# A change to a kernel

A Trainium2 kernel in raw Bass. Each change is traced through the code before it is run; then its result is given, and at the end why.

## The inputs

From the reference program:

~~~python
D_MODEL = 1024
BATCH = 1
SEQ = 512
DEPTH = 1
DEC_BATCH = 8
DEC_SEQ = 1
PAST_LEN = 512
PAGE_SIZE = 128
H_DIFF = 4
DH_DIFF = 64
H_DSA = 8
DH_DSA = 64
H_IDX = 8
DH_IDX = 64
TOPK_MAX = 256
N_GROUPS = 4
EXPERTS_PER_GROUP = 8
N_EXPERTS = N_GROUPS * EXPERTS_PER_GROUP
D_EXPERT = 512
TOP_K_EXPERTS = 2
ROPE_THETA = 10000.0
EPS = 1e-6
Q_BLOCK = 128
DSA_Q_BLOCK = 64
W_DIFF = H_DIFF * 2 * DH_DIFF
W_DSA = H_DSA * DH_DSA
W_IDX_Q = H_IDX * DH_IDX
SPLIT_SIZES = (W_DIFF, W_DIFF, W_DIFF, W_DSA, W_DSA, W_DSA, W_IDX_Q, DH_IDX, H_IDX, D_MODEL, D_MODEL)
P_TOTAL = 3 * W_DIFF + 3 * W_DSA + W_IDX_Q + DH_IDX + H_IDX + 2 * D_MODEL
kernel_name = 'diffattn_dsa_hiermoe_step'
~~~

The reference program's inputs, by name, type and shape:

~~~text
x_prompt: float32 [1, 512, 1024]
x_sample: float32 [8, 1, 1024]
cache_diff_k: float32 [1, 40, 128, 4, 2, 64]
cache_diff_v: float32 [1, 40, 128, 4, 128]
cache_dsa_k: float32 [1, 40, 128, 8, 64]
cache_dsa_v: float32 [1, 40, 128, 8, 64]
cache_idx_k: float32 [1, 40, 128, 64]
page_table: int32 [8, 4]
g_mix: float32 [1, 1024]
w_in: float32 [1, 1024, 5704]
g_q_diff: float32 [1, 64]
g_k_diff: float32 [1, 64]
lam_q1: float32 [1, 64]
lam_k1: float32 [1, 64]
lam_q2: float32 [1, 64]
lam_k2: float32 [1, 64]
g_subln: float32 [1, 128]
g_q_dsa: float32 [1, 64]
g_k_dsa: float32 [1, 64]
w_o_diff: float32 [1, 512, 1024]
w_o_dsa: float32 [1, 512, 1024]
w_out: float32 [1, 1024, 1024]
g_ffn: float32 [1, 1024]
w_group: float32 [1, 1024, 4]
w_router: float32 [1, 1024, 32]
w_gate: float32 [1, 32, 1024, 512]
w_up: float32 [1, 32, 1024, 512]
w_down: float32 [1, 32, 512, 1024]
~~~

## The kernel

This version passes the check below. Parts that the changes do not touch are left out, as marked.

~~~python
import concourse.bass as bass
from concourse import mybir
from contextlib import ExitStack
import numpy as np
F32, I32 = mybir.dt.float32, mybir.dt.int32
ALU = mybir.AluOpType
ACT = mybir.ActivationFunctionType
AX = mybir.AxisListType
D = 1024
KD = D // 128
SEQ, NS = 512, 8
NT = SEQ // 128
TILES = NT + 1
TOK = SEQ + NS
ROWS = [128] * NT + [NS]
H, DH = 8, 64
W = H * DH
# ... lines 18 to 25 left out
NE = NG * EG
DE = 512
CAP = 64
NX = 2 * TOK // CAP
NBLK = NE + NX
# ... lines 31 to 66 left out
class Chain:
    def __init__(self, eng, sem):
        self.eng, self.sem, self.n = eng, sem, 0
    def __call__(self, ins):
        self.n += 1
        ins.then_inc(self.sem, 1)
        self.eng.wait_ge(self.sem, self.n)
def bcast(ap, n, axis):
    shape = list(ap.shape)
    return ap.unsqueeze(axis).to_broadcast(shape[:axis] + [n] + shape[axis:])
ORDER = ["qi", "kw", "ks", "qs", "vs", "kd", "qd", "vd"]
UNITS = [(k, i) for k in ORDER for i in range(TILES)]
# ... lines 79 to 116 left out
def project(nc, io, s):
    U = len(UNITS)
    with ExitStack() as ctx:
        sb = lambda n, sh, dt=F32: ctx.enter_context(nc.sbuf_tensor("p_" + n, sh, dt))
        ps = lambda n, sh: ctx.enter_context(nc.psum_tensor("p_" + n, sh, F32))
        sem = lambda n: s.next_sems.append(nc.alloc_semaphore("p_" + n)) or s.next_sems[-1]
        sq = sb("sq", [128, 2, W])
        ms, rs = sb("ms", [128, 2, H]), sb("rs", [128, 2, H])
# ... lines 125 to 144 left out
        (proj, z_free, squared, ms_ready, rs_ready, y_ready, turned, turn_out, pool_chain, chain, x_ready, x_free, relu_done, relu_used,
         wi_ready, ptab_in, pages_in, kTi_ready, ss_ready, samp, blk0, zs_ready, newk_ready, tb_ready) = map(sem, (
             "proj z_free squared ms_ready rs_ready y_ready turned turn_out pool_chain chain x_ready x_free relu_done "
             "relu_used wi_ready ptab_in pages_in kTi_ready ss_ready samp blk0 zs_ready newk_ready tb_ready").split())
        stored = [sem(f"stored{n}") for n in range(ROWS_KEPT)]
        lams_in, lam_sum, lam_exp, q_stored = map(sem, "lams_in lam_sum lam_exp q_stored".split())
        consts_in, more_in, x_sq, scales, x_scaled, x_turned, evicted, gains_in, tables_made, more_consts = map(
            sem, "consts_in more_in x_sq scales x_scaled x_turned evicted gains_in tables_made more_consts".split())
        x_in = [sem(f"x_in{n}") for n in range(3)]
        x_arrived = [(x_in[0], 16), (x_in[1], 16)] + [(x_in[2], 32)] * (TILES - 2)
        msx, rsx = sb("msx", [128, TILES]), sb("rsx", [128, TILES])
        xn = s.T["kd"][:].rearrange("p j t -> p (j t)").rearrange("p (a d) -> p a d", a=2)
        junk = sq[:].rearrange("p a w -> p (a w)")
        x_bank = [tp, xs, tp, xs, xs]
# ... lines 159 to 165 stand in the diff
        extras = {prompt_units[n // 2]: IDX_STEPS[n:n + 2] for n in range(0, len(IDX_STEPS), 2)}
        y_of = {}
        slot_stores = [0] * ROWS_KEPT
# ... lines 169 to 180 left out
        def take_rows(i):
            p = ROWS[i]
            nc.vector.wait_ge(more_in, 16)
            for h in range(2):
                nc.vector.wait_ge(x_turned, 2 * i + h + 1)
                nc.vector.tensor_tensor(s.xT[:, 4 * h:4 * h + 4, 128 * i:128 * i + p],
                                        x_bank[i][h][:].rearrange("p (j t) -> p j t", j=4)[:, :, 0:p],
                                        bcast(s.gmix[:, 4 * h:4 * h + 4], p, 2), ALU.mult).then_inc(evicted, 1)
# ... lines 189 to 200 left out
        def fold_gains(g):
            nc.vector.wait_ge(gains_in, 80)
            for e in range(2):
                nc.vector.tensor_tensor(s.rg[:, g, e], s.rope[:, e], bcast(s.gains[:, g, :], TILES, 1), ALU.mult).then_inc(tables_made, 1)
# ... lines 205 to 209 left out
        def _(sp):
            sp.dma_start(s.x[:, 0, :], io["x_prompt"][0, 0:128, :]).then_inc(x_in[0], 16)
            sp.dma_start(s.c[:, C_MH:C_END], io["consts"][:, C_MH:C_END]).then_inc(consts_in, 16)
            sp.dma_start(s.ident, io["consts"][:, C_ID:C_LT]).then_inc(consts_in, 16)
# ... lines 214 to 353 left out
        def _(act):
            ns = nt = nx = nz = 0
            for i, p in enumerate(ROWS):
                act.wait_ge(*x_arrived[i])
                if i:
                    act.wait_ge(x_sq, i)
# ... lines 360 to 423 left out
        def _(pool):
# ... lines 425 to 433 left out
            for u, (k, i) in enumerate(UNITS):
                if k in NORMED:
# ... lines 436 to 447 left out
                    nc.gpsimd.tensor_tensor(tb[0:p, :].rearrange("p (h d) -> p h d", h=H), t0[0:p, :].rearrange("p (h d) -> p h d", h=H),
                                            bcast(s.rg[0:p, g, 1, i, :], H, 1), ALU.mult).then_inc(tb_ready, 1)
        @block.vector
        def _(dve):
# ... lines 452 to 459 left out
            def sums(u):
                nonlocal nm
                k, i = UNITS[u]
                if k in NORMED:
# ... lines 464 to 467 left out
                    nc.vector.tensor_reduce(ms[0:p, nm % 2, :], heads(sq[0:p, nm % 2, :]), AX.X, ALU.add).then_inc(ms_ready, 1)
                    nm += 1
            def finish(u):
# ... lines 471 to 495 left out
                else:
# ... lines 497 to 500 left out
                    nc.vector.tensor_tensor(heads(t0[0:p, :]), heads(bank[0:p, :]), bcast(rs[0:p, nr % 2, :], DH, 2), ALU.mult).then_inc(z_free, 1)
# ... lines 502 to 516 left out
                if k not in NORMED:
                    nc.vector.tensor_tensor(vb, src, bcast(sin, hh, 1), ALU.mult).then_inc(z_free, 1)
# ... lines 519 to 617 left out
def attend_prompt(nc, io, s):
    UN, JN = len(A_UNITS), len(JOBS)
    with ExitStack() as ctx:
        sb = lambda n, sh, dt=F32: ctx.enter_context(nc.sbuf_tensor("a_" + n, sh, dt))
        ps = lambda n, sh: ctx.enter_context(nc.psum_tensor("a_" + n, sh, F32))
        sem = lambda n: ctx.enter_context(nc.semaphore("a_" + n))
# ... lines 624 to 626 left out
        osq, on = sb("osq", [128, W]), sb("on", [128, W])
        oms, ors = sb("oms", [128, 4]), sb("ors", [128, 4])
        page, prods, qB, logit = s.key_page, s.key_prod, s.qB, s.logit
        S = [ps(f"S{n}", [128, W]) for n in range(2)]
        T = [ps(f"T{n}", [128, W]) for n in range(2)]
        O = [ps(f"O{n}", [128, W]) for n in range(2)]
        G = [ps(f"G{n}", [128, W]) for n in range(2)]
        (chain, scored, max_ready, p_ready, combined, turned, copied, pv_done, o_sq, o_ms, o_rs,
         pool_chain, o_ready, o_turned, o_done, gate_made, gate_out, k_used, k_summed, inv_ready, p_scaled, s_out) = map(sem, (
             "chain scored max_ready p_ready combined turned copied pv_done o_sq o_ms o_rs "
             "pool_chain o_ready o_turned o_done gate_made gate_out k_used k_summed inv_ready p_scaled s_out").split())
        O_d, O_s = O
        w_more = [sem(f"w_more{n}") for n in range(2)]
# ... lines 640 to 646 stand in the diff
        jobs_upto = lambda n: sum(j[3] <= n - LAG for j in JOBS)
        turns = []
        for q in range(JN):
            turns += [("job", q)] + [("out", t) for t in range(NT) if last_job[t, "d"] == q - OUT_LAG]
        bank_of = {use: T[x % 2] for x, use in enumerate(turns)}
        @block.sync
# ... lines 653 to 754 left out
        def _(act):
# ... lines 756 to 772 left out
            def gate(u):
# ... lines 774 to 777 left out
                nc.scalar.copy(logit[:, u % 3, :], G[u % 2][:, 0:HT]).then_inc(gate_out, 1)
# ... lines 779 to 806 left out
        def _(pool):
# ... lines 808 to 814 left out
            def inverse_rms(t):
# ... lines 816 to 818 left out
                nc.gpsimd.tensor_scalar(ors[:], oms[:], 1.0 / (2 * DH), EPS, ALU.mult, ALU.add).then_inc(pool_chain, 1)
                pool.wait_ge(pool_chain, t + 1)
# ... lines 821 to 827 left out
        def _(dve):
# ... lines 829 to 847 left out
            def output_scaled(t):
# ... lines 849 to 851 left out
                nc.vector.tensor_tensor(on[:].rearrange("p (h e) -> p h e", e=2 * DH), O_d[:].rearrange("p (h e) -> p h e", e=2 * DH),
                                        bcast(ors[:], 2 * DH, 2), ALU.mult).then_inc(o_ready, 1)
# ... lines 854 to 910 left out
OUT_TILES = [0, 1, NT, 2, 3]
HW = DE // 2
# ... lines 913 to 926 left out
def merge(nc, io, s):
    R = NS * H
    with ExitStack() as ctx:
        sb = lambda n, sh, dt=F32: ctx.enter_context(nc.sbuf_tensor("g_" + n, sh, dt))
        ps = lambda n, sh: ctx.enter_context(nc.psum_tensor("g_" + n, sh, F32))
        sem = lambda n: ctx.enter_context(nc.semaphore("g_" + n))
# ... lines 933 to 936 left out
        branch = sb("branch", [128, W])
# ... lines 938 to 946 left out
        od, oq, orr, orx = (sb(n, [128, NB * NS]) for n in ("od", "oq", "orr", "orx"))
        mh = sb("mh", [128, NB * NS])
# ... lines 949 to 957 stand in the diff
        small = scp[:, D:3 * 516]
        geq, gcand, pen, dgr, gexp = (small[:, 4 * n:4 * n + NG] for n in range(5))
        gm, gmin, dd, dl, gs, gden = (small[:, 24 + n:25 + n] for n in range(6))
        Lm, Lm2, C = (small[:, 40 + 32 * n:72 + 32 * n] for n in range(3))
        unfilled, early = small[0:CAP, 232:232 + NE], small[0:CAP, 264:264 + NE]
# ... lines 963 to 983 stand in the diff
        def _(sp):
            for m, (c, b, n) in enumerate(PAGES):
# ... lines 986 to 991 left out
            sp.dma_start(gT[:], io["g_ffn"][0].rearrange("(j p) -> p j", p=128), allow_slow_non_contiguous=True).then_inc(wr_in, 16)
            sp.dma_start(wr[:, :, 0:NG], io["w_group"][0].rearrange("(j p) c -> p j c", p=128)).then_inc(wr_in, 16)
            sp.dma_start(wr[:, :, NG:NG + NE], io["w_router"][0].rearrange("(j p) c -> p j c", p=128)).then_inc(wr_in, 16)
            sp.dma_start(s.gffn[:], io["g_ffn"][0].rearrange("(p j) -> p j", j=KD)).then_inc(wr_in, 16)
# ... lines 996 to 1001 left out
            sp.wait_ge(summed, 2 * TILES)
            load_expert(sp, io, s, 2, 1)
            sp.wait_ge(s.h_stored, 16 * TILES)
            load_expert(sp, io, s, 2, 2)
            sp.wait_ge(s.x_stored, 16 * TILES)
            load_expert(sp, io, s, FIRST, 0)
        @block.gpsimd
        def _(pool):
            pool.dma_start(s.wo[1], io["w_o_dsa"][0].rearrange("(j p) c -> p j c", p=128)).then_inc(s.wo_in[1], 16)
            nc.gpsimd.memset(aZ[:], 0.0).then_inc(zeros_ready, 1)
# ... lines 1012 to 1016 left out
            pool.wait_ge(zeros_ready, 2)
            pool.wait_ge(orr_ready, 1)
            nc.gpsimd.tensor_tensor(orx[:], orr[:], mh[:], ALU.pow).then_inc(o_rs, 1)
# ... lines 1020 to 1025 stand in the diff
                nc.gpsimd.tensor_scalar(rs[0:p, i:i + 1], ms[0:p, i:i + 1], 1.0 / D, EPS, ALU.mult, ALU.add).then_inc(pool_chain, 1)
                pool.wait_ge(pool_chain, a + 1)
                nc.gpsimd.tensor_tensor(rs[0:p, i:i + 1], rs[0:p, i:i + 1], s.c[0:p, C_MH:C_MH + 1], ALU.pow).then_inc(rms, 1)
        @block.tensor
        def _(pe):
# ... lines 1031 to 1051 left out
            def summing(i, h, between=()):
                if i == NT:
                    pe.wait_ge(ms_ready, 1)
                if order(i) == 0:
                    pe.wait_ge(merged_ready, KD)
                    pe.wait_ge(w_out_in[h], 16)
                else:
                    pe.wait_ge(x_done, half(i, h) - 2)
# ... lines 1060 to 1068 left out
            def values(c, b):
# ... lines 1070 to 1072 left out
                if b == 0:
                    pe.wait_ge(a_ready, 1 + "ds".index(k))
                    if k == "s":
                        pe.wait_ge(ov_ready, 1)
                for n in range(NPAGE):
                    m = PAGES.index((c, b, n))
                    pe.wait_ge(page_in[m % PLACES], 16 * (m // PLACES + 1))
                    nc.tensor.matmul(acc[32 * n:32 * n + 32, :], aZ[:, n, b, :], page[:, m % PLACES, :], start=b % group == 0,
                                     stop=n > 0 and b % group == group - 1, skip_group_check=True).then_inc(v_used, 1)
                if b % group == group - 1:
                    nc.tensor.matmul(acc[0:32, :], aN[k][:, 32 * (b // group):32 * (b // group) + 32], s.row["v" + k], start=False,
                                     stop=True, skip_group_check=True).then_inc(o_ready, 1)
# ... lines 1085 to 1092 left out
            def norm(i, h):
# ... lines 1094 to 1096 left out
                else:
                    pe.wait_ge(hT_out, half(i, h) - 2)
                pe.wait_ge(x_done, half(i, h))
# ... lines 1100 to 1102 left out
                last.then_inc(h_turned, 1)
            def logit(i):
                a, p = order(i), ROWS[i]
                if a == 0:
                    pe.wait_ge(wr_ready, 1)
                else:
                    pe.wait_ge(tab_in, a)
                for j in range(KD):
                    if j % 4 == 0:
                        pe.wait_ge(hT_out, half(i, j // 4))
                    last = nc.tensor.matmul(ring[2][0:p, 64 * (a % 2):64 * (a % 2) + NG + NE], hT[:, a % 2, j, 0:p], wr[:, j, :],
                                            start=j == 0, stop=j == KD - 1, skip_group_check=True)
                last.then_inc(logits, 1)
            def rank(i):
                a, p = order(i), ROWS[i]
                pe.wait_ge(decided, a + 1)
# ... lines 1119 to 1122 left out
                last.then_inc(ranked, 1)
            def tables(i):
                a, p = order(i), ROWS[i]
                at = lambda k: Rk[0:p, k].rearrange("p h c -> p (h c)")
                if a < TILES - 1:
                    pe.wait_ge(shares_in, a + 1)
                    for k in range(2):
                        last = nc.tensor.matmul(TB, at(k), Wk[0:p, :, k, :], start=a == 0 and k == 0, stop=False, skip_group_check=True)
                    last.then_inc(tabled, 1)
                    return
                pe.wait_ge(tab_in, a + 1)
                for k in range(2):
                    last = nc.tensor.matmul(TBt, at(k), Wk[0:p, 0, k, :], start=False, stop=k == 1, skip_group_check=True)
# ... lines 1136 to 1142 stand in the diff
            m = 0
            for sl in range(SLOTS_A):
                v, vb = VALUES_AT.get(sl, ("", []))
# ... lines 1146 to 1151 left out
                if sl == 0:
                    pe.wait_ge(sel_read, 1)
                    pe.wait_ge(nk_ready, 1)
                    nc.tensor.matmul(O[0:R, 16:32], s.c[0:NS, C_E:C_ET], nk[:].rearrange("b c h -> b (c h)"), start=True, stop=True).then_inc(nk_up, 1)
# ... lines 1156 to 1213 left out
        def _(act):
# ... lines 1215 to 1217 left out
            def exp(m):
# ... lines 1219 to 1221 left out
                nc.scalar.activation(gate_s[:, NS * m:NS * m + NS], g[:, SEQ:TOK], ACT.Sigmoid).then_inc(gs_exp, 1)
                nc.scalar.activation(g[:, 0:SEQ], g[:, 0:SEQ], ACT.Sigmoid).then_inc(g_exp, 1)
            def copy_norm(i, h):
                a, p = order(i), ROWS[i]
                act.wait_ge(h_turned, half(i, h))
                if a >= 2:
                    act.wait_ge(logits, a - 1)
                nc.scalar.copy(hT[:, a % 2, 4 * h:4 * h + 4, 0:p], ring[h][:].rearrange("p (j q) -> p j q", j=4)[:, :, 0:p]).then_inc(hT_out, 1)
            def store_x(i):
                act.dma_start(io["y_p"][128 * i:128 * i + ROWS[i], :] if i < NT else io["y_s"], s.x[0:ROWS[i], i, :]).then_inc(s.x_stored, 16)
            def square(i):
                a, p = order(i), ROWS[i]
                act.wait_ge(x_done, half(i, 1))
                if a:
# ... lines 1236 to 1253 stand in the diff
                act.wait_ge(rms, a + 1)
                nc.scalar.activation(gexp[0:p, :], dgr[0:p, :], ACT.Exp, scale=rs[0:p, i:i + 1], accum_out=gs[0:p, :]).then_inc(weighed, 1)
                act.wait_ge(differ, 2 * a + 2)
                nc.scalar.activation(dl[0:p, :], dd[0:p, :], ACT.Exp, scale=rs[0:p, i:i + 1]).then_inc(weighed, 1)
            gate_load(0)
            gate_load(1)
            for sl in range(SLOTS_A):
# ... lines 1261 to 1266 left out
                if sl - 1 in SOFTMAX_AT:
                    i = "ds".index(SOFTMAX_AT[sl - 1])
                    act.wait_ge(max_ready, i + 1)
# ... lines 1270 to 1298 stand in the diff
            link = Chain(dve, chain)
            v = nc.vector
            iota = lambda n: s.c[:, C_IOTA:C_IOTA + n]
            def merge_tile(m):
# ... lines 1303 to 1310 left out
                v.tensor_tensor(branch[:] if k else dst, ring[m % RING][:], g, ALU.mult).then_inc(y_read, 1)
                if k:
                    dve.wait_ge(y_read, m + 1)
                    v.tensor_tensor(dst, dst, branch[:], ALU.add).then_inc(merged_ready, 1)
            def add_x(i, h):
                dve.wait_ge(summed, half(i, h))
                dve.wait_ge(x_in, 32)
                if i < NT:
                    xs = s.x[:, i, W * h:W * h + W]
                    v.tensor_tensor(xs, S[h][:], xs, ALU.add).then_inc(x_done, 1)
                else:
# ... lines 1322 to 1324 left out
                    ins.then_inc(x_done, 1)
# ... lines 1326 to 1336 left out
            def weigh(k):
# ... lines 1338 to 1347 left out
                v.tensor_scalar(dg[:], s.ident[0:R, 0:R], pr[:, PAST:PAST + 1], None, ALU.mult).then_inc(weights, 1)
            def weights_turned(k):
                dve.wait_ge(p_turned, 1 + "ds".index(k))
                dve.wait_ge(zeros_ready, 1 if k == "d" else 3)
                if k == "d":
# ... lines 1353 to 1355 left out
                    v.tensor_reduce(aN[k][:], P[0:NS, 256:256 + R].rearrange("p (h c) -> p h c", c=2), AX.X, ALU.add).then_inc(a_ready, 1)
                else:
# ... lines 1358 to 1361 left out
                    v.tensor_copy(aN[k][:], P[0:NS, 256:256 + R]).then_inc(a_ready, 1)
            def own_heads(n):
# ... lines 1364 to 1367 left out
                v.tensor_tensor(prod[:].rearrange("p (h d) -> p h d", h=h), acc[:].rearrange("p (h d) -> p h d", h=h),
                                bcast(s.c[:, mask:mask + h], W // h, 2), ALU.mult).then_inc(ov_ready, 1)
# ... lines 1370 to 1387 left out
            def fold_gain():
                link(v.memset(both, -TAKEN))
                link(v.memset(one, -TAKEN))
                dve.wait_ge(wr_in, 64)
                v.tensor_tensor(wr[:], wr[:], bcast(gT[:], NG + NE, 2), ALU.mult).then_inc(wr_ready, 1)
            def decide(i):
                a, p = order(i), ROWS[i]
                on = lambda ap: ap[0:p]
                dve.wait_ge(logits, a + 1)
                LG = ring[2][0:p, 64 * (a % 2):64 * (a % 2) + NG]
                LE = ring[2][0:p, 64 * (a % 2) + NG:64 * (a % 2) + NG + NE]
                oh = s.oh[0:p, i]
                link(v.tensor_reduce(on(gm), LG, AX.X, ALU.max))
                v.tensor_scalar(on(dgr), LG, on(gm), None, ALU.subtract).then_inc(differ, 1)
# ... lines 1402 to 1407 left out
                v.tensor_tensor(on(dd), top[0:p, 1:2], top[0:p, 0:1], ALU.subtract).then_inc(differ, 1)
                link(v.tensor_copy(both[0:p, 0:2], top[0:p, 0:2]))
                link(v.match_replace(on(Lm2), on(both), on(Lm), TAKEN))
                v.tensor_scalar(on(C), on(Lm2), TAKEN, None, ALU.is_equal).then_inc(decided, 1)
                dve.wait_ge(decided, a + 1)
# ... lines 1413 to 1416 left out
            def place(i):
                a, p = order(i), ROWS[i]
                oh, rank = s.oh[0:p, i], s.rank[0:p, i]
                dve.wait_ge(ranked, a + 1)
                if a:
                    dve.wait_ge(tabled, a)
# ... lines 1423 to 1425 left out
                v.tensor_tensor(Rk[0:p, :, 0, :], bcast(iota(CAP)[0:p], 2, 1), bcast(rank, CAP, 2), ALU.is_equal)
                v.tensor_scalar(Wk[0:p, 0], oh, s.c[0:p, C_TOK + i:C_TOK + i + 1], None, ALU.mult).then_inc(tab_in, 1)
            def share(i):
                a, p = order(i), ROWS[i]
                oh, rank, wt = s.oh[0:p, i], s.rank[0:p, i], s.wt[0:p, i]
                v.tensor_tensor(Rk[0:p, :, 1, :], bcast(iota(CAP)[0:p], 2, 1), bcast(rank, CAP, 2), ALU.is_equal)
                dve.wait_ge(weighed, 2 * a + 2)
                link(v.tensor_scalar(gden[0:p], dl[0:p], 1.0, gs[0:p], ALU.add, ALU.mult))
# ... lines 1434 to 1441 stand in the diff
            link(v.tensor_copy(selb[:, PAST:PAST + 1], O[0:R, 0:1]))
            dve.sem_inc(sel_read, 1)
            for i, k in enumerate("ds"):
                link(v.tensor_tensor(prod[0:NS, :], s.row["q" + k], s.row["k" + k], ALU.mult))
                link(v.tensor_reduce(nk[:, i, :], prod[0:NS, :].rearrange("p (h d) -> p h d", h=H), AX.X, ALU.add))
            dve.sem_inc(nk_ready, 1)
# ... lines 1448 to 1453 stand in the diff
                if sl - 1 in SOFTMAX_AT:
                    largest(SOFTMAX_AT[sl - 1])
# ... lines 1456 to 1507 left out
            share(2)
# ... lines 1509 to 1511 left out
            dve.wait_ge(tabled, TILES)
            link(v.tensor_scalar(unfilled, TBt[0:CAP, :], 0.0, NO_ROW, ALU.is_equal, ALU.mult))
            v.scalar_tensor_tensor(s.table[:, 0:NE], TBt[0:CAP, :], -1.0, unfilled, ALU.add, ALU.add).then_inc(table_ready, 1)
            link(v.tensor_scalar(early, TBt[0:CAP, :], 1.0 + SEQ, NO_ROW, ALU.is_lt, ALU.mult))
# ... lines 1516 to 1522 stand in the diff
        ps = lambda n, sh: ctx.enter_context(nc.psum_tensor("e_" + n, sh, F32))
        sem = lambda n: ctx.enter_context(nc.semaphore("e_" + n))
        idx = sb("idx", [CAP, 2], I32)
        xg = s.xg
        xT = sb("xT", [128, 2, KD, CAP])
        hid = sb("hid", [128, HW])
        sig = den = a = hid
        s.ew[1][FIRST].append((4, sb("up", [128, 4 * DE]).rearrange("p (j c) -> p j c", c=DE)))
# ... lines 1531 to 1537 stand in the diff
        X, slot, few, blk, rl = (spare[:, 128 + 10 * n:138 + 10 * n] for n in range(5))
        eid = spare[:, 180:180 + NX + 1]
        unfilled, early = spare[0:CAP, 200:200 + NX], spare[0:CAP, 216:216 + NX]
        cmp = spare[:, 256:256 + NE * NX].rearrange("p (a b) -> p a b", a=NE)
        cmpe = spare[:, 768:768 + NE * NX].rearrange("p (b e) -> p b e", b=NX)
# ... lines 1543 to 1564 stand in the diff
                for h in range(2):
                    last = nc.tensor.matmul(pair(bank[CAP * h:CAP * h + CAP, 0:HW]), xT[:, j, b, :], own(weight_row(s, n, r, b), h),
                                            start=b == 0, stop=b == KD - 1)
            return last
        def turn_hidden():
            for f in range(2):
                last = nc.tensor.transpose(AT[:, f, :], every(a[:], f), s.ident[:])
# ... lines 1572 to 1580 left out
        last_in = [sem(f"last_in{b}") for b in range(4)]
# ... lines 1582 to 1588 left out
        def extra(eng, step, n=None):
            n = extra_blocks(eng) if n is None else n
            with eng.If(n > 0):
                eng.wait_ge(extra_ready, 1)
# ... lines 1593 to 1597 left out
        def _(sp):
# ... lines 1599 to 1605 left out
            def step(sp, b):
                e = sp.value_load(s.ctl[0:1, bass.ds(b, 1)], min_val=0, max_val=NE - 1)
                sp.wait_ge(y_out, b + NE)
                for n, wt in enumerate(EXPERT_WEIGHTS):
                    sp.dma_start(s.ew[n][0][0][1], s.expert(io[wt], e, n)).then_inc(s.ew_in[n][0], 16)
# ... lines 1611 to 1614 left out
        def _(pe):
            def rows(e):
# ... lines 1617 to 1620 left out
            nc.tensor.matmul(CT, s.c[:, C_ONE:C_CM], s.Cpre[:], start=True, stop=True, skip_group_check=True).then_inc(counted, 1)
            rows(0)
            for e in range(NE):
                j = e % 2
                pe.wait_ge(xT_out, e + 1)
                if e >= 2:
                    pe.wait_ge(a_ready, e - 1)
                pe.wait_ge(*weights_in(s, e, 0))
                up_product(G[j], j, 0, e % DEPTH[0]).then_inc(g_done, 1)
                pe.wait_ge(*weights_in(s, e, 1))
                up_product(U[j], j, 1, e % DEPTH[1]).then_inc(u_done, 1)
                if e + 1 < NE:
                    rows(e + 1)
                pe.wait_ge(a_ready, e + 1)
# ... lines 1635 to 1645 left out
            for m in range(M):
                p = ROWS[m // 2]
                last = nc.tensor.matmul(TB, Rk[0:p, m, :], Wk[0:p, m].rearrange("p x b -> p (x b)"), start=m == 0, stop=m == M - 1,
                                        skip_group_check=True)
            last.then_inc(extra_tabled, 1)
            def step(pe, b):
# ... lines 1652 to 1657 left out
                up_product(G[0], 0, 0, 0).then_inc(g_done, 1)
                pe.wait_ge(s.ew_in[1][0], b * 16 + uses(1) * 16 + 16)
                up_product(U[0], 0, 1, 0).then_inc(u_done, 1)
                pe.wait_ge(a_ready, b + NE + 1)
# ... lines 1662 to 1667 left out
        @block.scalar
        def _(act):
            for e in range(NE):
                j = e % 2
# ... lines 1672 to 1693 stand in the diff
        @block.vector
        def _(dve):
            v = nc.vector
            def spread(e):
# ... lines 1698 to 1700 left out
                v.tensor_tensor(xT[:, e % 2], TX[:], bcast(s.gffn[:], CAP, 2), ALU.mult).then_inc(xT_out, 1)
            link = Chain(dve, extra_chain)
            iota = lambda n: s.c[:, C_IOTA:C_IOTA + n]
            oh, rank = s.oh[:].rearrange("p t k e -> p (t k) e"), s.rank[:].rearrange("p t k -> p (t k)")
            wt = s.wt[:].rearrange("p t k -> p (t k)")
# ... lines 1706 to 1718 left out
            def slots_of_blocks():
# ... lines 1720 to 1725 left out
                link(v.tensor_tensor(cmpb, bcast(slot, NX, 2), bcast(s.c[:, C_THR:C_MH], M, 1), ALU.is_ge))
                link(v.tensor_reduce(blk, cmpb, AX.X, ALU.add))
                link(v.tensor_scalar(rl, blk, -float(CAP), None, ALU.mult))
                link(v.tensor_tensor(rl, rl, slot, ALU.add))
            def tables_of_blocks():
                for h in range(2):
                    v.tensor_tensor(Rk[:, :, CAP * h:CAP * h + CAP], bcast(iota(CAP), M, 1), bcast(rl, CAP, 2), ALU.is_equal)
                link(v.tensor_tensor(Bk, bcast(iota(NX), M, 1), bcast(blk, NX, 2), ALU.is_equal))
# ... lines 1734 to 1739 stand in the diff
                link(v.tensor_scalar(unfilled, TB[0:CAP, 0:NX], 0.0, NO_ROW, ALU.is_equal, ALU.mult))
# ... lines 1741 to 1757 stand in the diff
                v.tensor_copy(aT[:], AT[:]).then_inc(aT_out, 1)
                if e + 1 < NE:
                    spread(e + 1)
# ... lines 1761 to 1765 left out
                    tables_of_blocks()
            tables_out()
            def step(dve, b):
# ... lines 1769 to 1778 stand in the diff
            extra(dve, step)
        @block.gpsimd
        def _(pool):
            pool.wait_ge(s.h_stored, 16 * TILES)
# ... lines 1783 to 1804 left out
            def step(pool, b):
                pool.wait_ge(y_added, b * 32 + NE * 32)
                pool.wait_ge(x_turned, b + NE)
                nc.gpsimd.tensor_copy(idx[:, 0:1], s.table[:, bass.ds(b + NE, 1)]).then_inc(idx_ready, 1)
                nc.gpsimd.tensor_copy(idx[:, 1:2], s.to_s[:, bass.ds(b + NE, 1)]).then_inc(idx_ready, 1)
# ... lines 1810 to 1820 left out
def step_kernel(nc, io):
# ... lines 1822 to 1824 left out
    s.rows = nc.dram_tensor("token_rows", (TOK, D), F32, kind="Internal").ap()
# ... lines 1826 to 1830 left out
    with ExitStack() as top:
        sb = tensors(top, "k_")
        sem = lambda n: top.enter_context(nc.semaphore(n))
        s.x = sb("x", [128, TILES, D])
        s.c = sb("c", [128, C_END])
        s.ident = s.c[:, C_ID:C_LT]
# ... lines 1837 to 1841 left out
        s.rowbuf = sb("rows", [128, 6, W])
# ... lines 1843 to 1846 left out
        spare = s.x[:].rearrange("p t d -> p (t d)").rearrange("p (a w) -> p a w", w=W)
        s.key_page, s.key_prod, s.qB = spare[:, 0:KEY_PLACES], spare[:, 4:6], spare[:, 6:8]
        s.logit = s.x[:].rearrange("p t d -> p (t d)")[:, 8 * W:8 * W + 3 * HT].rearrange("p (n t) -> p n t", n=3)
        s.w_in = [sem(f"w_in{n}") for n in range(2)]
        s.key_in = [sem(f"key_in{n}") for n in range(KEY_PLACES)]
        s.v_stored = sem("v_stored")
        s.qB_in = [sem(f"qB_in{n}") for n in range(2)]
        s.wo_in = [sem(f"wo_in{n}") for n in range(2)]
# ... lines 1855 to 1872 left out
        sb = tensors(top, "x_")
        s.page = sb("page", [128, PLACES, W])
        s.w_out = sb("w_out", [128, 2, KD, W])
        s.merged = sb("merged", [128, NT, D])
        s.oh = sb("oh", [128, TILES, 2, NE])
        s.rank, s.wt = sb("rank", [128, TILES, 2]), sb("wt", [128, TILES, 2])
        s.Cpre = sb("Cpre", [128, NE])
# ... lines 1880 to 1886 stand in the diff
        down = lambda ap: ap.rearrange("p (j c) -> p j c", c=D)
        flat = lambda ap: ap.rearrange("p j c -> p (j c)")
        whole = lambda *slots: [[(0, ap)] for ap in slots]
        x, spare_rows = s.x[:].rearrange("p t d -> p (t d)"), s.rowbuf[:, 0:2].rearrange("p n w -> p (n w)")
        s.ew = [whole(s.w[:, 0], up(s.oTs[:].rearrange("p k j t -> p (k j t)")[:, 0:KD * DE]), s.w_out[:, 0], up(x[:, 0:KD * DE])),
                whole(s.w[:, 1], up(s.side[:]), up(flat(s.merged[:]))) + [[(0, up(spare_rows)), (2, up(x[:, KD * DE:]))]],
                whole(down(flat(s.xT[:])[:, 0:4 * D]), down(flat(s.page[:])), down(flat(s.w_out[:, 1])))]
        s.ew_in = [[sem(f"ew_in{n}{j}") for j in range(DEPTH[n])] for n in range(3)]
        s.xg_in = [sem(f"xg_in{n}") for n in range(2)]
        s.x_stored, s.h_stored = sem("x_stored"), sem("h_stored")
# ... lines 1897 to 1918 left out
~~~

## The check

Each version is built for the chip and then run in the instruction-level simulator with its race detector on. The run must end, and the outputs must be finite and agree with the reference within bounds. A version can fail by a data race, a semaphore race, a deadlock, NaN or inf, wrong values, a read of memory that it has not written, or a refusal by the build. The simulator fills memory that was never written with NaN and refuses most reads of bytes that still belong to an earlier tile. The race detector takes semaphore waits and drains, with what follows from them, as order. Queue order serves between TensorE's matmuls and transposes, except in the row-tile case below; on another engine it does not order a compute instruction's write after an earlier compute instruction's read, whatever the distance. It also counts as data races, when nothing orders them, two engines on one PSUM bank and 32-partition quadrant, reads included; two matmuls from different row tiles of one tiling mode into one bank and quadrant; and two Pool instructions in which different Q7 cores both read or both write the same 16 partitions, the cores being counted from each operand's start partition. A wait on an engine's compute instruction covers its earlier compute instructions. Most reads of SBUF or PSUM bytes last written under another tensor's name are refused, padding included.

## Change 1, to the kernel above

~~~diff
--- before.py
+++ after.py
@@ -159,7 +159,7 @@
         lams = t0[:, 0:4 * DH].rearrange("p (n d) -> p n d", n=4)
         lprod = t0[:, 4 * DH:6 * DH].rearrange("p (n d) -> p n d", n=2)
         lsum, lexp = t0[:, 6 * DH:6 * DH + 2], t0[:, 6 * DH + 2:6 * DH + 4]
-        block = ctx.enter_context(nc.Block())
+        block = ctx.enter_context(nc.Block(no_gpsimd_drain=True))
         SAMPLE_AT = IDX_FROM
         X_SAMPLE = PAIRS + 3
         prompt_units = [u for u in range(IDX_FROM + 2, U) if UNITS[u][1] < NT]
@@ -640,7 +640,7 @@
         logit_stored = [sem(f"logit_stored{n}") for n in range(3)]
         page_in, qB_in = s.key_in, s.qB_in
         nc.clear_and_free_semaphores(s.next_sems)
-        block = ctx.enter_context(nc.Block())
+        block = ctx.enter_context(nc.Block(no_gpsimd_drain=True))
         pairs_before = lambda n: sum(k == "d" and h % 2 for _, k, h in A_UNITS[:n])
         singles_before = lambda n: sum(k == "s" for _, k, _ in A_UNITS[:n])
         last_job = {(t, kind): max(q for q, j in enumerate(JOBS) if j[:2] == (t, kind)) for t in range(NT) for kind in "ds"}
@@ -949,9 +949,8 @@
         S0, P, O = ps("S0", [128, W]), ps("P", [128, W]), s.bankO
         S = [S0, P]
         wr, gT = sb("wr", [128, KD, NG + NE]), sb("gT", [128, KD])
-        ms, rs = sb("ms", [128, TILES]), sb("rs", [128, TILES])
+        ms, rs = sb("ms", [128, TILES]), s.rs
         rows = s.rowbuf[:].rearrange("p n w -> p (n w)")
-        hn = rows[:, 0:D]
         hT = rows[:, D:3 * D].rearrange("p (a j q) -> p a j q", a=2, j=KD)
         raw_s = rows[0:NS, D:3 * D]
         junk = scp[:, 0:D]
@@ -963,21 +962,22 @@
         prank = small[:, 296:296 + 2 * NE].rearrange("p (k e) -> p k e", k=2)
         top, both, one = (small[:, 368 + 8 * n:376 + 8 * n] for n in range(3))
         Rk = branch[:, 0:4 * CAP].rearrange("p (k h c) -> p k h c", k=2, h=2)
-        Wk = branch[:, 4 * CAP:4 * CAP + 4 * NE].rearrange("p (x k e) -> p x k e", x=2, k=2)
-        TB, TBt, TBw = O[:, 256:256 + 2 * NE], O[:, 256:256 + NE], O[:, 256 + NE:256 + 2 * NE]
+        Wk = branch[:, 4 * CAP:4 * CAP + 6 * NE].rearrange("p (x k e) -> p x k e", x=3, k=2)
+        TB, TBt, TBw = O[:, 256:256 + 3 * NE], O[:, 256:256 + NE], O[:, 256 + NE:256 + 3 * NE]
         (made, g_exp, gs_exp, y_read, chain, merged_ready, raw_ready, turned, summed, x_done, x_in, sel_up, sel_read, nk_ready, nk_up,
          nk_read, sc_ready, max_ready, p_ready, weights, p_turned, a_ready, v_used, o_ready, ov_ready, ext_ready,
          oq_ready, o_sum, orr_ready, o_rs, oT_ready, ms_ready, zeros_ready) = map(sem, (
              "made g_exp gs_exp y_read chain merged_ready raw_ready turned summed x_done x_in sel_up sel_read nk_ready nk_up "
              "nk_read sc_ready max_ready p_ready weights p_turned a_ready v_used o_ready ov_ready ext_ready "
              "oq_ready o_sum orr_ready o_rs oT_ready ms_ready zeros_ready").split())
-        (wr_in, wr_ready, x_sq, pool_chain, rms, hn_ready, h_turned, hT_out, logits, differ, decided, weighed, ranked, tab_in, shares_in, tabled,
-         table_ready) = map(sem, ("wr_in wr_ready x_sq pool_chain rms hn_ready h_turned hT_out logits differ decided weighed ranked tab_in "
+        (wr_in, wr_ready, x_sq, pool_chain, rms, h_turned, hT_out, logits, differ, decided, weighed, ranked, tab_in, shares_in, tabled,
+         table_ready) = map(sem, ("wr_in wr_ready x_sq pool_chain rms h_turned hT_out logits differ decided weighed ranked tab_in "
                                   "shares_in tabled table_ready").split())
+        rs_clear = sem("rs_clear")
         w_out_in = [sem(f"w_out_in{n}") for n in range(2)]
         gate_in = [sem(f"gate_in{n}") for n in range(2)]
         page_in = [sem(f"page_in{n}") for n in range(PLACES)]
-        block = ctx.enter_context(nc.Block())
+        block = ctx.enter_context(nc.Block(no_gpsimd_drain=True))
         order = OUT_TILES.index
         half = lambda i, h: 2 * order(i) + h + 1
         @block.sync
@@ -1020,6 +1020,7 @@
             pool.wait_ge(v_used, 2 * NPAGE * NS)
             pool.dma_start(s.x[:, 0:NT, :], io["x_prompt"][0].rearrange("(i p) d -> p i d", p=128)).then_inc(x_in, 16)
             pool.dma_start(s.x[0:NS, NT, :], io["x_sample"][:, 0, :]).then_inc(x_in, 16)
+            pool.wait_ge(rs_clear, 1)
             for a, i in enumerate(OUT_TILES):
                 p = ROWS[i]
                 pool.wait_ge(x_sq, a + 1)
@@ -1136,7 +1137,7 @@
                 last.then_inc(tabled, 1)
                 pe.wait_ge(shares_in, a + 1)
                 for k in range(2):
-                    last = nc.tensor.matmul(TBw, at(k), Wk[0:p, 1, k, :], start=False, stop=k == 1, skip_group_check=True)
+                    last = nc.tensor.matmul(TBw, at(k), Wk[0:p, 1:3, k, :], start=False, stop=k == 1, skip_group_check=True)
                 last.then_inc(tabled, 1)
             nc.tensor.matmul(P[0:R, :], s.c[0:NS, C_E:C_ET], s.sel_s[:, 0:PAST], start=True, stop=True)
             nc.tensor.matmul(O[0:R, 0:1], s.c[0:NS, C_E:C_ET], s.sel_s[:, PAST:PAST + 1], start=True, stop=True).then_inc(sel_up, 1)
@@ -1236,18 +1237,10 @@
                     act.wait_ge(x_sq, a)
                 nc.scalar.activation(junk[0:p, :], s.x[0:p, i, :], ACT.Square, accum_out=ms[0:p, i:i + 1]).then_inc(x_sq, 1)
                 if i != OUT_TILES[-1]:
-                    store_x(i)
-            def scale(i):
-                a, p = order(i), ROWS[i]
-                act.wait_ge(rms, a + 1)
-                if a:
-                    act.wait_ge(s.h_stored, 16 * a)
-                nc.scalar.activation(hn[0:p, :].rearrange("t (j q) -> t j q", j=KD), s.x[0:p, i, :].rearrange("t (q j) -> t j q", j=KD), ACT.Copy,
-                                     scale=rs[0:p, i:i + 1]).then_inc(hn_ready, 1)
-                act.wait_ge(hn_ready, a + 1)
-                act.dma_start(s.rows[128 * i:128 * i + p, :], hn[0:p, :]).then_inc(s.h_stored, 16)
-                if i == OUT_TILES[-1]:
-                    store_x(i)
+                    store_rows(i)
+                store_x(i)
+            def store_rows(i):
+                act.dma_start(s.rows[128 * i:128 * i + ROWS[i], :], s.x[0:ROWS[i], i, :]).then_inc(s.h_stored, 16)
             def shares(i):
                 a, p = order(i), ROWS[i]
                 act.wait_ge(differ, 2 * a + 1)
@@ -1270,29 +1263,26 @@
                     nc.scalar.activation(pr[:], sc[:], ACT.Exp, bias=nb[:, i:i + 1], scale=DH ** -0.5, accum_out=sm[:, i:i + 1]).then_inc(p_ready, 1)
                 exp(sl)
             square(0)
-            scale(0)
             copy_norm(0, 0)
             copy_norm(0, 1)
             shares(0)
             copy_norm(1, 0)
             square(1)
             copy_norm(1, 1)
-            scale(1)
             square(NT)
             copy_norm(NT, 0)
             copy_norm(NT, 1)
-            scale(NT)
             shares(1)
             copy_norm(2, 0)
             copy_norm(2, 1)
             square(2)
-            scale(2)
             shares(NT)
             shares(2)
             copy_norm(3, 0)
+            act.wait_ge(x_done, 2 * TILES)
+            store_rows(3)
             copy_norm(3, 1)
             square(3)
-            scale(3)
             shares(3)
         @block.vector
         def _(dve):
@@ -1434,8 +1424,9 @@
                 link(v.reciprocal(wt[:, 0:1], gden[0:p]))
                 link(v.tensor_tensor(wt[:, 1:2], wt[:, 0:1], dl[0:p], ALU.mult))
                 for k in range(2):
-                    last = v.tensor_scalar(Wk[0:p, 1, k], oh[:, k, :], wt[:, k:k + 1], None, ALU.mult)
-                last.then_inc(shares_in, 1)
+                    v.tensor_scalar(Wk[0:p, 1, k], oh[:, k, :], wt[:, k:k + 1], None, ALU.mult)
+                dve.wait_ge(rms, a + 1)
+                v.tensor_scalar(Wk[0:p, 2], oh, rs[0:p, i:i + 1], None, ALU.mult).then_inc(shares_in, 1)
                 link(v.tensor_tensor(s.Cpre[0:p], s.Cpre[0:p], C[0:p], ALU.add))
             dve.wait_ge(sel_up, 1)
             link(v.tensor_copy(selb[:, 0:PAST], P[0:R, :]))
@@ -1448,6 +1439,7 @@
             link(v.memset(s.oh[:], 0.0))
             link(v.memset(s.rank[:], 0.0))
             link(v.memset(s.wt[:], 0.0))
+            v.memset(rs[:], 0.0).then_inc(rs_clear, 1)
             link(v.memset(s.Cpre[:], 0.0))
             jb = lambda ap: ap.rearrange("p (j b) -> p j b", j=NB)
             for sl in range(SLOTS_A):
@@ -1516,7 +1508,7 @@
             link(v.scalar_tensor_tensor(s.to_s[:, 0:NE], TBt[0:CAP, :], -1.0 - SEQ, early, ALU.add, ALU.add))
             share(3)
             dve.wait_ge(tabled, TILES + 1)
-            v.tensor_copy(s.share[:, 0:NE], TBw)
+            v.tensor_copy(s.share[:, :, 0:NE], TBw.rearrange("p (x e) -> p x e", x=2))
 def experts(nc, io, s):
     with ExitStack() as ctx:
         sb = lambda n, sh, dt=F32: ctx.enter_context(nc.sbuf_tensor("e_" + n, sh, dt))
@@ -1531,7 +1523,7 @@
         aT = sb("aT", [128, 2, 128])
         y = [sb(f"y{n}", [CAP, D]) for n in range(2)]
         TX, AT = ps("TX", [128, KD, CAP]), s.bankO[:, 0:256].rearrange("p (f t) -> p f t", f=2)
-        CT, TB = s.bankO[:, 320:320 + NE], s.bankO[:, 352:352 + 2 * NX]
+        CT, TB = s.bankO[:, 320:320 + NE], s.bankO[:, 352:352 + 3 * NX]
         spare = s.w[:, 0].rearrange("p j c -> p (j c)")
         M = 2 * TILES
         cnt, xe, Xi, Xex = (spare[:, NE * n:NE * n + NE] for n in range(4))
@@ -1543,22 +1535,22 @@
         big = spare[:, 1280:1280 + M * NE].rearrange("p (m e) -> p m e", m=M)
         cmpb = spare[:, 1600:1600 + M * NX].rearrange("p (m b) -> p m b", m=M)
         Bk = spare[:, 1760:1760 + M * NX].rearrange("p (m b) -> p m b", m=M)
-        Wk = spare[:, 1920:1920 + 2 * M * NX].rearrange("p (m x b) -> p m x b", m=M, x=2)
-        Rk = spare[:, 2240:2240 + M * 2 * CAP].rearrange("p (m c) -> p m c", m=M)
+        Wk = spare[:, 1920:1920 + 3 * M * NX].rearrange("p (m x b) -> p m x b", m=M, x=3)
+        Rk = spare[:, 2400:2400 + M * 2 * CAP].rearrange("p (m c) -> p m c", m=M)
         G, U, Y = ([ps(f"{k}{n}", [128, w]) for n in range(2)] for k, w in (("G", W), ("U", W), ("Y", W)))
         (x_turned, xT_out, g_done, u_done, gated, chain, a_ready, a_turned, aT_out, d_done, y_out, idx_ready, x_started, y_added, y_passed, counted, extra_chain, extra_in,
          extra_tabled, extra_ready, extra_counted) = map(sem, (
             "x_turned xT_out g_done u_done gated chain a_ready a_turned aT_out d_done y_out idx_ready x_started y_added y_passed counted extra_chain extra_in "
             "extra_tabled extra_ready extra_counted").split())
         xg_in = s.xg_in
-        block = ctx.enter_context(nc.Block())
+        block = ctx.enter_context(nc.Block(no_gpsimd_drain=True))
         own = lambda ap, h: ap.rearrange("p (q f) -> p q f", f=4)[:, :, 2 * h:2 * h + 2]
         pair = lambda ap: ap.rearrange("p (q f) -> p q f", f=2)
         every = lambda ap, f: ap.rearrange("p (q f) -> p f q", f=2)[:, f, :]
         uses = lambda n: len(range(0, NE, DEPTH[n]))
         def turn_rows(j):
             for b in range(KD):
-                last = nc.tensor.transpose(TX[:, b, :], xg[j][:, 128 * b:128 * b + 128], s.ident[0:CAP, 0:CAP])
+                last = nc.tensor.transpose(TX[:, b, :], xg[j].rearrange("s (q b) -> s b q", b=KD)[:, b, :], s.ident[0:CAP, 0:CAP])
             return last
         def up_product(bank, j, n, r):
             for b in range(KD):
@@ -1672,22 +1664,22 @@
                 act.wait_ge(g_done, e + 1)
                 if e:
                     act.wait_ge(a_ready, e)
-                nc.scalar.activation(sig[:], G[j][:, 0:HW], ACT.Sigmoid).then_inc(gated, 1)
+                nc.scalar.activation(sig[:], G[j][:, 0:HW], ACT.Sigmoid, scale=s.share[:, 1, e:e + 1]).then_inc(gated, 1)
                 act.wait_ge(d_done, e + 1)
                 if e >= 2:
                     act.wait_ge(y_added, 32 * (e - 1))
                 for h in range(2):
                     last = nc.scalar.activation(y[j][:, W * h:W * h + W], Y[j][CAP * h:CAP * h + CAP, :], ACT.Copy,
-                                                scale=s.share[CAP * h:CAP * h + CAP, e:e + 1])
+                                                scale=s.share[CAP * h:CAP * h + CAP, 0, e:e + 1])
                 last.then_inc(y_out, 1)
             def step(act, b):
                 act.wait_ge(g_done, b + NE + 1)
-                nc.scalar.activation(sig[:], G[0][:, 0:HW], ACT.Sigmoid).then_inc(gated, 1)
+                nc.scalar.activation(sig[:], G[0][:, 0:HW], ACT.Sigmoid, scale=s.share[:, 1, bass.ds(b + NE, 1)]).then_inc(gated, 1)
                 act.wait_ge(d_done, b + NE + 1)
                 act.wait_ge(y_added, b * 32 + NE * 32)
                 for h in range(2):
                     last = nc.scalar.activation(y[0][:, W * h:W * h + W], Y[0][CAP * h:CAP * h + CAP, :], ACT.Copy,
-                                                scale=s.share[CAP * h:CAP * h + CAP, bass.ds(b + NE, 1)])
+                                                scale=s.share[CAP * h:CAP * h + CAP, 0, bass.ds(b + NE, 1)])
                 last.then_inc(y_out, 1)
                 act.nop()
             extra(act, step)
@@ -1734,6 +1726,8 @@
                 for k in range(2):
                     own = lambda ap: ap.rearrange("p (t k) b -> p t k b", k=2)[:, :, k]
                     v.tensor_tensor(own(Wk[:, :, 0, :]), own(Bk), bcast(s.c[:, C_TOK:C_THR], NX, 2), ALU.mult)
+                for k in range(2):
+                    v.tensor_tensor(own(Wk[:, :, 2, :]), own(Bk), bcast(s.rs[:], NX, 2), ALU.mult)
                 v.tensor_tensor(Wk[:, :, 1, :], Bk, bcast(wt, NX, 2), ALU.mult).then_inc(extra_in, 1)
             def tables_out():
                 dve.wait_ge(extra_tabled, 1)
@@ -1741,17 +1735,18 @@
                 link(v.scalar_tensor_tensor(s.table[:, NE:NBLK], TB[0:CAP, 0:NX], -1.0, unfilled, ALU.add, ALU.add))
                 link(v.tensor_scalar(early, TB[0:CAP, 0:NX], 1.0 + SEQ, NO_ROW, ALU.is_lt, ALU.mult))
                 link(v.scalar_tensor_tensor(s.to_s[:, NE:NBLK], TB[0:CAP, 0:NX], -1.0 - SEQ, early, ALU.add, ALU.add))
-                v.tensor_copy(s.share[:, NE:NBLK], TB[:, NX:2 * NX]).then_inc(extra_ready, 1)
+                v.tensor_copy(s.share[:, :, NE:NBLK], TB[:, NX:3 * NX].rearrange("p (x b) -> p x b", x=2)).then_inc(extra_ready, 1)
             spread(0)
             for e in range(NE):
                 j = e % 2
                 dve.wait_ge(gated, e + 1)
-                v.tensor_tensor(den[:], sig[:], G[j][:, 0:HW], ALU.mult).then_inc(chain, 1)
+                scale = s.share[:, 1, e:e + 1]
+                v.scalar_tensor_tensor(den[:], G[j][:, 0:HW], scale, sig[:], ALU.mult, ALU.mult).then_inc(chain, 1)
                 dve.wait_ge(chain, e + 1)
                 dve.wait_ge(u_done, e + 1)
                 if e:
                     dve.wait_ge(a_turned, e)
-                v.tensor_tensor(a[:], den[:], U[j][:, 0:HW], ALU.mult).then_inc(a_ready, 1)
+                v.scalar_tensor_tensor(a[:], U[j][:, 0:HW], scale, den[:], ALU.mult, ALU.mult).then_inc(a_ready, 1)
                 dve.wait_ge(a_turned, e + 1)
                 if e:
                     dve.wait_ge(d_done, e)
@@ -1769,10 +1764,11 @@
                 dve.wait_ge(x_turned, b + NE + 1)
                 v.tensor_tensor(xT[:, 0], TX[:], bcast(s.gffn[:], CAP, 2), ALU.mult).then_inc(xT_out, 1)
                 dve.wait_ge(gated, b + NE + 1)
-                v.tensor_tensor(den[:], sig[:], G[0][:, 0:HW], ALU.mult).then_inc(chain, 1)
+                scale = s.share[:, 1, bass.ds(b + NE, 1)]
+                v.scalar_tensor_tensor(den[:], G[0][:, 0:HW], scale, sig[:], ALU.mult, ALU.mult).then_inc(chain, 1)
                 dve.wait_ge(chain, b + NE + 1)
                 dve.wait_ge(u_done, b + NE + 1)
-                v.tensor_tensor(a[:], den[:], U[0][:, 0:HW], ALU.mult).then_inc(a_ready, 1)
+                v.scalar_tensor_tensor(a[:], U[0][:, 0:HW], scale, den[:], ALU.mult, ALU.mult).then_inc(a_ready, 1)
                 dve.wait_ge(a_turned, b + NE + 1)
                 v.tensor_copy(aT[:], AT[:]).then_inc(aT_out, 1)
                 dve.nop()
@@ -1880,7 +1876,8 @@
         s.gffn = sb("gffn", [128, KD])
         s.table, s.ctl = sb("table", [CAP, NBLK], I32), sb("ctl", [1, NX + 1], I32)
         s.to_s = sb("to_s", [CAP, NBLK], I32)
-        s.share = sb("share", [128, NBLK])
+        s.share = sb("share", [128, 2, NBLK])
+        s.rs = sb("rs", [128, TILES])
         s.bankO = top.enter_context(nc.psum_tensor("x_O", [128, W], F32))
         s.xg = [s.rowbuf[0:CAP, 2 * n + 2:2 * n + 4, :].rearrange("p a w -> p (a w)") for n in range(2)]
         up = lambda ap: ap.rearrange("p (j c) -> p j c", c=DE)
~~~

### Trace

1. Hunks in order.
- Four `nc.Block()` calls (project, attend_prompt, merge, experts) gain `no_gpsimd_drain=True`.
- merge: `rs` becomes `s.rs` [128,5]; `hn` goes. `Wk` grows from 2 to 3 planes at branch columns 256..447. `TB` becomes O columns 256..351 and `TBw` 64 columns. `hn_ready` goes and `rs_clear` comes.
- Pool waits on `rs_clear`. PE's last `TBw` product takes planes 1:3.
- ACT: `scale` is deleted. `square` now ends with `store_rows` (except tile 3) and `store_x`; `store_rows(3)` sits before `copy_norm(3, 1)`.
- DVE: `share` adds plane 2 from `rs`; `rs` is cleared; the final copy fills `s.share[:, :, 0:NE]`.
- experts: `TB` 48 columns, `Wk` grown to 3 planes and `Rk` moved in spare, strided `turn_rows`, and a per-row scale in the sigmoid and both DVE products, static and dynamic.
- Top level: `s.share` [128,2,NBLK] and `s.rs`.

2. Is the algebra kept? Formerly hn column j*128+q held rs*x[8q+j], and `turn_rows` took 128 consecutive columns. Raw x is stored now, and `"s (q b) -> s b q"` at b picks x[8q+b], the same element without rs. G and U thus lack rs. The sigmoid gets `scale=share[:,1,e]`, den = G*scale*sig and a = U*scale*den. That is silu(rs G)*(rs U), so the values agree. An empty slot has scale 0 and share 0, giving 0 for finite stale rows.

3. Does plane 2 carry rs to 128 slot rows? `at(k)` flattens Rk[0:p,k] to h*c = 128 columns, so `TBw` is 128 by 64: columns 0..31 share, 32..63 rs. The copy views it as "(x e)" with x=2, matching `s.share[:, :, 0:NE]`. For tiles a=0..3 the product spans all three planes (96 columns). For a=4, `TBt` takes plane 0 and `TBw` planes 1:3. The start flag is only at a=0, k=0, and that product writes all 96 columns, so every later product accumulates. All 96 columns are in one bank.

4. Wk's order: `share` issues the two plane-1 writes, then plane 2 with `shares_in`. In-order completion on DVE covers the former two. Reuse for tile a follows `dve.wait_ge(tabled, a)` in `place`. The size is 256+192=448 of 512 floats.

5. Can `rs` be raced or unwritten? The DVE memset increments `rs_clear`, and Pool waits before its first write to `rs`. Pool's pow increments `rms`, and `share` does `dve.wait_ge(rms, a + 1)`: 1 for tile 0, 3 for tile NT, 5 for tile 3. Rows 8..127 of column NT stay 0. The experts read of `s.rs[:]` is on DVE, which had waited rms 5.

6. Could the new waits deadlock? `weighed` 2a+2 already needs ACT's `act.wait_ge(rms, a + 1)`, so the rms wait adds no dependency. `act.wait_ge(x_done, 2 * TILES)` precedes `copy_norm(3, 1)`, whose h_turned 10 comes from `norm(3,1)` after its own `pe.wait_ge(x_done, half(i, h))` = 10. It is no stronger. The memset for `rs_clear` stands before DVE's slot loop, so Pool gets it.

7. experts spare: Wk is 1920+480=2400, and Rk begins at 2400 and ends at 3680, below the 4096 of a KD*DE slot. TB is 352..399, clear of CT 320..351. The lambda `own` reads k late, and k is the local of both loops, so planes 0 and 2 each take both k. `bcast(s.rs[:], NX, 2)` is [128,5,16], the same shape as the target.

8. Operand rules: `scalar_tensor_tensor` takes G or U from PSUM and hid from SBUF, one PSUM tensor, which the PSUM page of the Trainium skill permits. The pointer scalar [128,1] is fp32. In the extra path `extra` has each engine wait on `extra_ready`, incremented by the share copy. Space grows by about 200 bytes a partition.

9. Missing gpsimd drain: in project the visible last Pool product increments `tb_ready`. In merge the last pow is taken through rms 5, and in attend the pow chain feeds `o_rs`. The left-out Pool lines and the builder's exact action cannot be settled here; nothing printed leaves a Pool compute write unwaited.

10. Now the removed block. `scale(3)` held `act.wait_ge(hn_ready, a + 1)` with a=4, then the rows DMA, then `store_x(3)`. So x_stored's last 16 was issued after ACT knew both of its reads of x tile 3 were over. What replaces that wait? `square(3)` now issues
`nc.scalar.activation(junk..., s.x[0:p, i, :], ACT.Square, ...).then_inc(x_sq, 1)`
and directly `store_x(i)`, a DMA from ACT. Nothing waits on x_sq 5 in between.

11. Who writes x after that? SP: `sp.wait_ge(s.x_stored, 16 * TILES)` then `load_expert(sp, io, s, FIRST, 0)`. Slot 3 of `s.ew[0]` is `up(x[:, 0:KD * DE])`, columns 0..4095, which includes tile 3 at 3072..4095. For squares 0, 1, NT and 2, the next square's `act.wait_ge(x_sq, a)` closes each read: `square(3)` waits 4. The fifth read has its increment taken only by Pool (`pool.wait_ge(x_sq, a + 1)`) and onward by rms; SP waits on neither.

12. Does the DMA's completion carry the activation's? The PSUM page separates sequencer instructions from engine ones: the sequencer waits for dispatch, not completion. The DMA page puts the transfer on the SDMA engines. An x_stored of 80 therefore shows that the DMAs landed, not that the Square finished reading. SP's other waits, summed 10 and h_stored 80, come from PE and from `store_rows(3)`, issued before `square(3)`. No printed path joins the Square to SP's write. In time, a Square of 1024 elements (about 1.1 µs) likely ends before the store and reload, so values would survive, but the detector takes waits, not time.

13. Other readers of x tile 3: PE's transposes are covered by h_turned 10, taken in `copy_norm(3, 1)` before `store_x(3)`. Both stores are covered by SP's h_stored and x_stored waits. DVE's add is covered by x_done 10.

14. Weighing: values, shapes, space and waits trace clean. The one open pair is ACT's Square read of s.x tile 3 against SP's expert load into the same bytes, on every schedule if a DMA's completion is not taken to cover its issuer's earlier activation. A checker that does count it as covering would let the version through. The undrained Pool blocks are a smaller doubt. The forecast is a data race.

Verdict before the run: it fails with a data race (chance of passing: 42 in 100).

### Result

The version failed with a data race.

~~~text
RaceCondition: Single-core race (core 0)
WRITE(k_x) without proper synchronization with prior op READ(k_x) which is Activation instruction #395, but this WRITE is only synchronized with Activation instructions through #391. The current op is SDMA packets on HWDGE queue of SP (qSPDynamicHW) engines 0,1,2,3,4,5,6,7,8,9,10,11,12,13,14,15 (#248 on engine 0).
Prior Instruction I-6922 : ACT Activation wait:S[g_x_sq]>=4 out=[dt.float32@g_scp_set:[[1548, 128], [1, 1024]], dt.float32@g_ms_set+3:[[5, 128], [1, 1]]] in=[dt.float32@k_x_set+3072:[[5120, 128], [1, 1024]], 0, 1, 0] func=ActivationFunctionType.Square  update:S[g_x_sq]++1
Current Instruction I-6120 :  SP DMACopy wait:S[x_stored]>=80 out=[dt.float32@k_x_set:[[5120, 128], [1, 4096]]] in=[dt.float32@in_w_gate_set+1572864:[[4096, 128], [1, 4096]]] queue=qSPDynamicHW mode=Copy oob_is_err=True cce_op=AluOpType.bypass single_packet=False ant_dge_precooked=True  update:S[ew_in03]+=16
~~~

## Trying a fix

Steps 10 to 12 found it. I-6922 is `square(3)`, reading `k_x` from 3072; I-6120 is SP's FIRST load over columns 0..4095, after `x_stored` 80. The repair must make that load follow `x_sq` 5, so the wait goes beside SP's other guards.

~~~diff
--- before.py
+++ after.py
@@ -1005,4 +1005,5 @@
             load_expert(sp, io, s, 2, 2)
             sp.wait_ge(s.x_stored, 16 * TILES)
+            sp.wait_ge(x_sq, TILES)
             load_expert(sp, io, s, FIRST, 0)
         @block.gpsimd
~~~

`x_sq` receives exactly five increments, the last from `square(3)`, so the SP load is ordered after the reported read. ACT needs nothing from this load to reach that Square, so no cycle of waits arises, and no space is added. The remaining risk is a fault in the experts block that the stop hid: the missing Pool drains, the moved tables or the dynamic share columns. Steps 2, 3, 7 and 8 hold there, so a pass is likely. Chance of passing: 84 in 100.

The patched version passed the check.

The pass confirms that SP's wait on the Square's own count supplies the missing order. The patch cures the fault and keeps the whole change. A wait on ACT for `x_sq` 5 before the last `store_x(i)` would also serve. The pass also removes the forecast's doubt about a hidden fault, as far as the check goes; the patched version was not run on a chip.

## Why change 1 failed

The message shows SP's load ordered only after Activation instructions through #391, while the Square that reads the same bytes is #395. By the PSUM page of the Trainium skill, the sequencer waits for dispatch, not completion. So the count of a DMA issued right after the Square does not cover the Square.

In the passing kernel `scale(3)` protected the read: ACT waited for `rms` 5 and `hn_ready` 5 before `store_x(3)`. The order is missing on a chip too, though the Square would likely end before the store and reload.

The trace in hindsight. Steps 10 to 12 decided it and hold. Recounted: Wk ends at 1920+480=2400, Rk at 3680, `branch` is used to 448, TB is 352..399, and the top-level tensors grow by 192+20=212 bytes a partition.

The result settles step 12's question: the check does not take a DMA's completion to cover its issuer's earlier activation. Step 9's doubt about `no_gpsimd_drain=True` rested on left-out Pool lines. The patched version keeps all four of those calls and passes, so the check accepts them. Step 11 took slot 3 for `FIRST`, whose definition is not printed; the target tensor and the semaphore `ew_in03` in the message bear it out.

To carry over. When a change deletes a step that waited for an engine's result before a DMA was issued, list every engine read that this wait also covered. Check that whoever overwrites those bytes is ordered after the read's completion. It can wait for the read's own semaphore, or for something issued after such a wait. The count of a later DMA is not enough if its issuer had neither drained nor passed a wait that covers the read, such as one on a later compute instruction of the reading engine.
